# A change to a kernel

A Trainium2 kernel in raw Bass for eight cores. Each change is traced through the code before it is run; then its result is given, and at the end why.

## The inputs

From the reference program:

~~~python
D_MODEL = 2048
BATCH = 8
SEQ = 2048
DEPTH = 1
MEM_LEN = 256
CONV_WIDTH = D_MODEL // 4
CONV_GROUPS = 8
CONV_K = 3
DIFF_WIDTH = D_MODEL // 2
DIFF_VDIM = 128
DIFF_HALF = 64
DIFF_HEADS = DIFF_WIDTH // DIFF_VDIM
MEM_WIDTH = D_MODEL // 4
MEM_HEADS = 4
MEM_HEAD_DIM = MEM_WIDTH // MEM_HEADS
MIX_WIDTH = CONV_WIDTH + DIFF_WIDTH + MEM_WIDTH
IN_SPLITS = [CONV_WIDTH, CONV_WIDTH, CONV_WIDTH,
             DIFF_WIDTH, DIFF_WIDTH, DIFF_WIDTH, MEM_WIDTH]
IN_WIDTH = sum(IN_SPLITS)
ROT_DIM = DIFF_HALF // 4
ROPE_THETA = 500000.0
FFN_HIDDEN = -(-(8 * D_MODEL) // (3 * 256)) * 256
Q_BLOCK = 128
EPS = 1e-6
kernel_name = "hybrid_conv_diffattn_memxattn_layer"
def setup_inputs(seed: int = 0) -> dict:
    key = jax.random.key(seed)
    ks = jax.random.split(key, 26)
    f32 = jnp.float32
    L, D = DEPTH, D_MODEL
    def nrm(k, shape, scale):
        return jax.random.normal(k, shape, f32) * scale
    def gain(k, shape):
        return 1.0 + 0.05 * jax.random.normal(k, shape, f32)
    x = jax.random.normal(ks[0], (BATCH, SEQ, D), f32)
    mem = jax.random.normal(ks[1], (BATCH, MEM_LEN, D), f32)
    offsets = jax.random.randint(ks[2], (BATCH, 1), 0, 4096, dtype=jnp.int32)
    positions = offsets + jnp.arange(SEQ, dtype=jnp.int32)[None, :]
    return {
        "x": x,
        "mem": mem,
        "positions": positions,
        "g_mix": gain(ks[3], (L, D)),
        "g_mem": gain(ks[4], (L, D)),
        "w_in": nrm(ks[5], (L, D, IN_WIDTH), D ** -0.5),
        "conv_w": nrm(ks[6], (L, CONV_K, CONV_WIDTH), CONV_K ** -0.5),
        "g_conv_out": gain(ks[7], (L, CONV_WIDTH)),
        "g_dq": gain(ks[8], (L, DIFF_HALF)),
        "g_dk": gain(ks[9], (L, DIFF_HALF)),
        "lam_q1": nrm(ks[10], (L, DIFF_HALF), 0.1),
        "lam_k1": nrm(ks[11], (L, DIFF_HALF), 0.1),
        "lam_q2": nrm(ks[12], (L, DIFF_HALF), 0.1),
        "lam_k2": nrm(ks[13], (L, DIFF_HALF), 0.1),
        "g_sub": gain(ks[14], (L, DIFF_VDIM)),
        "w_mem_kv": nrm(ks[15], (L, D, 2 * MEM_WIDTH), D ** -0.5),
        "g_mq": gain(ks[16], (L, MEM_HEAD_DIM)),
        "g_mk": gain(ks[17], (L, MEM_HEAD_DIM)),
        "g_mem_out": gain(ks[18], (L, MEM_WIDTH)),
        "w_o": nrm(ks[19], (L, MIX_WIDTH, D), MIX_WIDTH ** -0.5),
        "g_ffn": gain(ks[20], (L, D)),
        "w_gate": nrm(ks[21], (L, D, FFN_HIDDEN), D ** -0.5),
        "w_up": nrm(ks[22], (L, D, FFN_HIDDEN), D ** -0.5),
        "w_down": nrm(ks[23], (L, FFN_HIDDEN, D), FFN_HIDDEN ** -0.5),
    }
~~~

## The kernel

This version passes the check below. Parts that the changes do not touch are left out, as marked.

~~~python
import contextlib
import itertools
import numpy as np
import concourse.bass as bass
import concourse.mybir as mybir
from concourse.bass_utils import run_bass_kernel_spmd
F32 = mybir.dt.float32
BF16 = mybir.dt.bfloat16
I32 = mybir.dt.int32
AF = mybir.ActivationFunctionType
ALU = mybir.AluOpType
AX = mybir.AxisListType
ENGS = ("pe", "act", "dve", "pool", "sp")
S = 2048
D = 2048
NT = 16
KC = 16
HID = 5632
NHC = 44
NU = 4
UC = 11
# ... lines 22 to 28 stand in the diff
    def __init__(self, name, alone=False):
        self.name = name
        self.w = None
        self.r = {}
        self.alone = alone
class Op:
    __slots__ = ("eng", "fn", "waits", "signal", "tick", "dma", "pos")
    def __init__(self, eng, fn):
        self.eng = eng
        self.fn = fn
        self.waits = []
        self.signal = False
        self.tick = None
        self.dma = None
        self.pos = None
class Prog:
    def __init__(self, nc):
        self.nc = nc
        self.streams = {e: [] for e in ENGS}
        self.waited = {e: {} for e in ENGS}
        self.dma_count = {}
        self.final_tokens = []
    def _add_wait(self, o, eng, t):
        wd = self.waited[eng]
        if t[0] == "c":
            if t[1] == eng and eng == "pe":
                return
            if wd.get(t[1], -1) >= t[2]:
                return
            wd[t[1]] = t[2]
            self.streams[t[1]][t[2]].signal = True
            o.waits.append(t)
        else:
            if wd.get(("d", t[1]), -1) >= t[2]:
# ... lines 63 to 100 left out
    def settle(self, eng, bufs):
        o = Op(eng, None)
        o.pos = len(self.streams[eng])
        for b in bufs:
            if b.w is not None:
                self._add_wait(o, eng, b.w)
            for t in b.r.values():
                self._add_wait(o, eng, t)
        self.streams[eng].append(o)
    def emit(self):
        nc = self.nc
        fin_waits = list(self.final_tokens)
# ... lines 113 to 121 left out
        with contextlib.ExitStack() as es:
# ... lines 123 to 126 left out
            def run(ename, eng):
# ... lines 128 to 140 left out
                if ename == "sp":
# ... lines 142 to 159 left out
            def _(eng):
                run("sp", eng)
# ... lines 162 to 165 left out
        mult = 2 if dtype in (F32, I32) else 1
# ... lines 167 to 172 left out
class SlotPool:
    def __init__(self, P, name, slots, loads):
        self.P = P
        self.name = name
        self.slots = slots
        self.bufs = [Buf("%s%d" % (name, i)) for i in range(len(slots))]
        self.loads = loads
        self.next = 0
        self.free = list(range(len(slots)))
        self.where = {}
        self.pump()
    def pump(self):
        while self.free and self.next < len(self.loads):
            si = self.free.pop(0)
            key, fn = self.loads[self.next]
            self.next += 1
            o_ap, i_ap = fn(self.slots[si])
            self.P.op("pool", lambda e, o_ap=o_ap, i_ap=i_ap: e.dma_start(out=o_ap, in_=i_ap),
                      writes=[self.bufs[si]], dma_key="%s%d" % (self.name, si))
            self.where[key] = si
    def get(self, key):
        si = self.where[key]
        return self.slots[si], self.bufs[si]
    def release(self, key):
        si = self.where.pop(key)
        self.free.append(si)
        self.pump()
GAP = -1.0
# ... lines 201 to 203 left out
def build():
# ... lines 205 to 217 left out
    with contextlib.ExitStack() as es:
        NAR = 106416
        arena_t = es.enter_context(nc.sbuf_tensor("arena", [128, NAR], BF16))
        ps = es.enter_context(nc.psum_tensor("ps", [128, 4096], F32))
        AR = Arena(arena_t[:, :], NAR)
        P = Prog(nc)
# ... lines 224 to 240 left out
        def run_due(force=False):
            i = 0
            while i < len(soon):
                if force or soon[i][0] <= tickno[0]:
                    soon.pop(i)[1]()
                    i = 0
                else:
                    i += 1
        def tick():
            tickno[0] += 1
            run_due()
        fbanks = [list(range(8))]
        def take():
            while not fbanks[0]:
                assert soon
                tick()
            return fbanks[0].pop(0)
        def give(b):
            fbanks[0].append(b)
# ... lines 260 to 293 left out
        bhT = [Buf("hT%d" % t) for t in range(NT)]
        NV = NT * 2 * 129
        QKTs, Vxs, setbase = [None, None], [None, None], [None, None]
        for s_ in (1, 0):
# ... lines 298 to 300 left out
            Vxs[s_] = AR.alloc(NV)[:, 0:NV].rearrange("p (t h d) -> p t h d", t=NT, h=2)
        bQs = [[Buf("Q%d_%d" % (s_, t)) for t in range(NT)] for s_ in range(2)]
        bVs = [[Buf("V%d_%d" % (s_, t)) for t in range(NT)] for s_ in range(2)]
# ... lines 304 to 309 left out
        bPT = [Buf("PT0"), Buf("PT1")]
# ... lines 311 to 320 left out
        brs = Buf("rs")
# ... lines 322 to 327 left out
        btts = [Buf("tt0")]
        bavss = [[Buf("av%d" % i) for i in range(4)] for _ in range(2)]
        bysb = [Buf("y0"), Buf("y1")]
        bmst = [Buf("mst0"), Buf("mst1")]
# ... lines 332 to 361 left out
        def xload(t):
            s_ = t % 3
            src = x_d[t * 128:(t + 1) * 128, :] if t < NT else mem_d[(t - NT) * 128:(t - NT + 1) * 128, :]
            P.op("sp", lambda e: e.dma_start(out=xs[s_], in_=src), writes=[bxs[s_]], dma_key="xs%d" % s_)
        def wl(blk, ui, k=16):
            n = 4096 // k
            P.op("pool", lambda e: e.dma_start(out=U[ui].rearrange("p (k n) -> p k n", k=k), in_=wmix_d[blk].rearrange("p (k n) -> p k n", k=k)),
                 writes=[bU[ui]], dma_key="w%d" % ui)
        xload(0)
        P.op("sp", lambda e: e.dma_start(out=posi, in_=pos_d), writes=[brope], dma_key="pos")
        P.op("sp", lambda e: e.dma_start(out=tmpc, in_=cst_d[:, NPC:NPC + 640]), writes=[btmpc], dma_key="cst1")
        P.op("sp", lambda e: e.dma_start(out=cst, in_=cst_d[:, 0:NPC]), writes=[bcst], dma_key="cst")
        xload(1)
        xload(2)
        for blk, ui in ((6, 0), (7, 1), (8, 2)):
            wl(blk, ui)
# ... lines 378 to 386 left out
        dve(lambda e: e.memset(Vxs[0][:, :, :, 128:129], 1.0), [], bVs[0])
# ... lines 388 to 419 left out
        def rsqrt_act(dst, src, n, reads, writes):
            act(lambda e: e.activation(out=dst, in_=src, func=AF.Ln, scale=1.0 / n, bias=epsb), list(reads) + [beps], writes)
# ... lines 422 to 426 left out
        def trans_rows(xb_, bxb_, g_fm, dstT, dcols, bdst):
            for g in range(2):
# ... lines 429 to 441 left out
                yield 8 * T128
# ... lines 443 to 446 left out
        def mm_group(out, lhs, rhs, nk, reads, bk, cost, step):
            for k0 in range(0, nk, step):
# ... lines 449 to 455 left out
                yield cost * (min(nk, k0 + step) - k0)
# ... lines 457 to 467 left out
        def head_norm(bk, si, gain, ng, nd, rope_t):
# ... lines 469 to 475 left out
            def h2():
                rsqrt_act(st8[:, 8:8 + ng], st8[:, 0:ng], float(nd), [bst8[si]], [bst8[si]])
                if rope_t is not None:
# ... lines 479 to 485 left out
                    pool(lambda e: e.tensor_tensor(out=a3.rearrange("p g (s f) -> p g s f", s=2), in0=t3[:, :, 0:16].rearrange("p g (s f) -> p g s f", s=2), in1=cb, op=ALU.mult), [btmp[si], brope, brs], [ba, brs])
                    pool(lambda e: e.tensor_tensor(out=b3[:, :, 0:8], in0=t3[:, :, 8:16], in1=sn, op=ALU.mult), [btmp[si], brope], [bb1])
                    pool(lambda e: e.tensor_tensor(out=b3[:, :, 8:16], in0=t3[:, :, 0:8], in1=sp_, op=ALU.mult), [btmp[si], brope], [bb2])
                    pool(lambda e: e.tensor_tensor(out=t3[:, :, 0:16], in0=a3, in1=b3, op=ALU.add), [ba, bb1, bb2], [btmp[si], brs])
# ... lines 490 to 492 left out
                                              in1=st8[:, 8:8 + ng].unsqueeze(2).to_broadcast([128, ng, nd]), op=ALU.mult), [btmp[si], bst8[si]], [bqb[si]])
                done.append(1)
            done = []
            after(1, h1)
            return done
        def mid_tr(keep=1):
            if len(pend_tr) > keep:
                f, rd = pend_tr.pop(0)
                while not rd:
                    tick()
                bk = take()
                f(bk, 0)
                give(bk)
                yield 4 * T128
        def proj_tile(hp, t, uqk, uv):
            s_ = hp % 2
            QKT, Vx = QKTs[s_], Vxs[s_]
            tsl = slice(t * 128, (t + 1) * 128)
            si = tcnt[0] % 2
            tcnt[0] += 1
            wq, wv = wpair(uqk), w16(uv)
            bk = take()
            mg = mm_group(bank(bk), lambda kc: hT[:, kc, tsl], lambda kc: wq[:, :, kc, :], 16, [bU[uqk], bU[uqk + 1], bhT[t]], bk, T512, 4)
            for _ in range(3):
                yield next(mg)
            yield from mid_tr()
            yield from mg
            rd = head_norm(bk, si, c_gqk, 8, 64, t)
            pend_tr.append((lambda b_, off: qk_tail(QKT[:, :, tsl], bQs[s_][t], si, b_, off), rd))
            bk = take()
            yield from mm_group(bank(bk, 256), lambda kc: hT[:, kc, tsl], lambda kc: wv[:, kc, :], 16, [bU[uv], bhT[t]], bk, T256, 8)
            act(lambda e: e.activation(out=Vx[:, t, :, 0:128], in_=bank(bk, 256).rearrange("p (h d) -> p h d", h=2), func=AF.Copy), [PB[bk]], [bVs[s_][t]])
            give(bk)
        def flush_tr():
            while pend_tr:
# ... lines 528 to 537 stand in the diff
        bcstg = [Buf("cstg0"), Buf("cstg1")]
        bssq = [Buf("ssq%d" % g) for g in range(4)]
        braw = [[Buf("raw%d_%d" % (j, g)) for g in range(4)] for j in range(4)]
        bmixd = [[Buf("mixd%d_%d" % (c, g)) for g in range(4)] for c in range(12)] + [[[Buf("mixd%d_%d" % (c, g)) for g in range(8)] for c in range(12, 13)][0]]
        mixT = hT
        bMT = [[Buf("mixT%d_%d" % (g, c)) for c in range(4)] for g in range(4)]
        pend_sq = [None]
        def mix_load(tg):
            P.settle("sp", bhT[4 * tg:4 * tg + 4])
            tsl = slice(tg * 512, (tg + 1) * 512)
            P.op("sp", lambda e: e.dma_start(out=mixT[:, 0:3, tsl], in_=raw_d[0:3, :, tsl].rearrange("c p t -> p c t")),
                 reads=[braw[k][tg] for k in range(3)], writes=[bMT[tg][0]], dma_key="mx0_%d" % tg)
            P.op("sp", lambda e: e.dma_start(out=mixT[:, 4:10, tsl], in_=mix_d[4:10, :, tsl].rearrange("c p t -> p c t")),
                 reads=[bmixd[k][tg] for k in range(4, 10)], writes=[bMT[tg][2]], dma_key="mx1_%d" % tg)
            P.op("sp", lambda e: e.dma_start(out=mixT[:, 12:16, tsl], in_=mix_d[12:16, :, tsl].rearrange("c p t -> p c t")),
                 reads=bmixd[12][2 * tg:2 * tg + 2], writes=[bMT[tg][3]], dma_key="mx2_%d" % tg)
        def conv_scale(tg):
            tsl = slice(tg * 512, (tg + 1) * 512)
            for j in range(4):
                b = bMT[tg][j // 3]
                dve(lambda e, j=j: e.scalar_tensor_tensor(out=mixT[:, j, tsl], in0=mixT[:, j, tsl], scalar=c_gconv[:, j:j + 1], in1=ssq[:, tg, :], op0=ALU.mult, op1=ALU.mult),
                    [b, bcst, bssq[tg]], [b])
        def conv_sq():
            if pend_sq[0] is not None:
                j, tg, i = pend_sq[0]
                pend_sq[0] = None
                bk = take()
                pe(lambda e: e.matmul(bank(bk), lhsT=onesb, rhs=sqc[i], start=True, stop=True), [bsqc[i], bones], [PB[bk]])
                if j == 0:
                    dve(lambda e: e.tensor_copy(ssq[:, tg, :], bank(bk)), [PB[bk]], [bssq[tg]])
                else:
                    dve(lambda e: e.tensor_tensor(out=ssq[:, tg, :], in0=bank(bk), in1=ssq[:, tg, :], op=ALU.add), [PB[bk], bssq[tg]], [bssq[tg]])
                give(bk)
                yield T512
# ... lines 572 to 575 left out
        def conv(j, ua, ub):
            wA, wB = w16(ua), w16(ub)
            for tg in range(4):
                tsl = slice(tg * 512, (tg + 1) * 512)
                rt = bhT[4 * tg:4 * tg + 4]
                i = tg % 2
                z = z2[i]
                zc = z[:, 16:528]
                c0 = 128 * (j % 2)
                bk = take()
                yield from mm_group(bank(bk), lambda kc: wA[:, kc, 0:128], lambda kc: hT[:, kc, tsl], 16, [bU[ua]] + rt, bk, T512, 4)
                act(lambda e, bk=bk: e.activation(out=uS, in_=bank(bk), func=AF.Copy), [PB[bk]], [buS])
                give(bk)
                bk = take()
                mg = mm_group(bank(bk), lambda kc: wA[:, kc, 128:256], lambda kc: hT[:, kc, tsl], 16, [bU[ua]] + rt, bk, T512, 4)
                yield next(mg)
                yield next(mg)
                yield from conv_sq()
                yield from mg
                if tg == 0:
                    pool(lambda e, z=z: e.memset(z[:, 0:16], 0.0), [], [bz2[i]])
                else:
                    dve(lambda e, z=z, zp=z2[1 - i]: e.tensor_copy(z[:, 14:16], zp[:, 526:528]), [bz2[1 - i]], [bz2[i]])
                dve(lambda e, bk=bk, zc=zc: e.tensor_tensor(out=zc, in0=bank(bk), in1=uS, op=ALU.mult), [PB[bk], buS], [bz2[i]])
                give(bk)
                dve(lambda e, zc=zc: e.tensor_scalar(out=y1, in0=zc, scalar1=c_convw[:, j, 2:3], scalar2=None, op0=ALU.mult), [bz2[i], bcst], [by1])
                dve(lambda e, z=z: e.scalar_tensor_tensor(out=y1, in0=z[:, 15:527], scalar=c_convw[:, j, 1:2], in1=y1, op0=ALU.mult, op1=ALU.add), [bz2[i], bcst, by1], [by1])
                dve(lambda e, z=z: e.scalar_tensor_tensor(out=y1, in0=z[:, 14:526], scalar=c_convw[:, j, 0:1], in1=y1, op0=ALU.mult, op1=ALU.add), [bz2[i], bcst, by1], [by1])
                bk = take()
                yield from mm_group(bank(bk), lambda kc: wB[:, kc, c0:c0 + 128], lambda kc: hT[:, kc, tsl], 16, [bU[ub]] + rt, bk, T512, 4)
                dve(lambda e, bk=bk: e.tensor_tensor(out=y1, in0=bank(bk), in1=y1, op=ALU.mult), [PB[bk], by1], [by1])
                give(bk)
                def c1(i=i, tsl=tsl, tg=tg):
                    act(lambda e: e.activation(out=sqc[i], in_=y1, func=AF.Square), [by1], [bsqc[i]])
                    if j < 3:
                        pool(lambda e: e.tensor_copy(cstg[i], y1), [by1], [bcstg[i]])
                        P.op("sp", lambda e: e.dma_start(out=raw_d[j][:, tsl], in_=cstg[i]), reads=[bcstg[i]], writes=[braw[j][tg]], dma_key="raw%d" % i)
                    else:
                        P.settle("pool", bhT[4 * tg:4 * tg + 4])
                        pool(lambda e: e.tensor_copy(mixT[:, 3, tsl], y1), [by1], [bMT[tg][1]])
                        mix_load(tg)
                    pend_sq[0] = (j, tg, i)
                after(2, c1)
        def conv_flush():
            for _ in range(4):
                yield GAP
            yield from conv_sq()
        conv_bufs = bz2 + [buS, by1] + bsqc + bcstg + bssq
# ... lines 624 to 626 left out
        def attn(hp, mem=None):
            s_ = hp % 2
            QKT, Vx = QKTs[s_], Vxs[s_]
            steps = [(hh, g, s) for hh in range(2) for g in range(8) for s in range(g + 1)]
            def qk(i, hh, g, s):
# ... lines 632 to 641 left out
                pe(f, [bQs[s_][2 * g], bQs[s_][2 * g + 1], bQs[s_][2 * s], bQs[s_][2 * s + 1]], [PB[sp_], PB[sp_ + 1]])
            def pv(i, hh, g, s):
# ... lines 644 to 657 left out
                pe(f, [bPT[i % 2], bVs[s_][2 * s], bVs[s_][2 * s + 1]], [PB[4], PB[5]])
            def finish(h, gp, par):
                if not fbanks[0]:
# ... lines 661 to 670 left out
                pe(tr, [bysb[par], bsm], [PB[bk]])
# ... lines 672 to 674 left out
                else:
                    dve(lambda e: e.tensor_copy(out=mst[par], in_=pvb[:, 0:512]), [PB[bk]], [bmst[par]])
                    P.op("sp", lambda e: e.dma_start(out=mix_d[mo][:, tsl], in_=mst[par]), reads=[bmst[par]], writes=[bmixd[mo][gp]], dma_key="mst%d" % par)
                give(bk)
            def epilogue(hh, g):
                h = 2 * hp + hh
# ... lines 681 to 683 left out
                av, bavs = avs[par], bavss[par]
# ... lines 685 to 691 left out
                dve(lambda e: e.tensor_tensor(out=t4, in0=o4, in1=r4, op=ALU.mult), ab + [bs], [btts[0]])
                dve(lambda e: e.scalar_tensor_tensor(out=av[:, 256 * od:256 * od + 256].rearrange("p (q d) -> p q d", q=2), in0=t4[:, :, 1, :], scalar=neglam, in1=t4[:, :, 0, :], op0=ALU.mult, op1=ALU.add),
                    [btts[0], blam], bavs[2 * od:2 * od + 2])
                for qt in range(2):
                    n = 2 * od + qt
                    dve(lambda e, n=n: e.scalar_tensor_tensor(out=junk, in0=av[:, n * 128:(n + 1) * 128], scalar=1.0, in1=av[:, n * 128:(n + 1) * 128], op0=ALU.mult, op1=ALU.mult, accum_out=st[:, 4 + n:5 + n]),
                        [bavs[n]], [btts[0], bs])
                if od:
# ... lines 700 to 702 left out
                    after(5, lambda: pool(lambda e: e.tensor_tensor(out=ysb[par].rearrange("p (n c) -> p n c", n=4), in0=av.rearrange("p (n c) -> p n c", n=4),
                                                                    in1=c_gsub.unsqueeze(1).to_broadcast([128, 4, 128]), op=ALU.mult), bavs + [bcst], [bysb[par]]))
                    after(9, lambda: finish(h, gp, par))
            rest = list(range(len(steps)))
# ... lines 707 to 717 left out
            while cur is not None:
# ... lines 719 to 722 left out
                act(lambda e, src=src, dst=dst, scale=scale: e.activation(out=dst, in_=src, func=AF.Exp, scale=scale), [PB[sp_], PB[sp_ + 1]], [bPT[i % 2]])
                if diag:
                    dm = PT[i % 2].rearrange("p (b c) -> p b c", b=4)[:, :, 0:128]
                    dve(lambda e, dm=dm: e.tensor_tensor(out=dm, in0=dm, in1=masknb.unsqueeze(1).to_broadcast([128, 4, 128]), op=ALU.min), [bPT[i % 2], bsm], [bPT[i % 2]])
                cur = nxt(i + 1)
                yield wt
# ... lines 729 to 731 left out
                while cur is None and mem is not None and mem.left():
                    yield 1.0
                    cur = nxt(i + 1)
                i += 1
        def phase(att, fill, rate):
            credit = 0.0
            done = False
            used = left = 0.0
            for w in att:
                tick()
                credit = min(credit + w * rate, 3 * rate)
                while credit > 0 and not done:
                    c = next(fill, None)
                    if c is None:
                        done = True
                    elif c < 0:
                        break
                    else:
                        tick()
                        credit -= c
                        used += c
            for c in fill:
                tick()
                left += max(c, 0)
            LOG.append((rate, used, left, credit))
        def chain_(*gs):
            for g in gs:
                if callable(g):
                    g()
                else:
                    yield from g
# ... lines 763 to 770 left out
        for t in range(NT):
            drain(trans_rows(xb[t % 2], bxb[t % 2], c_gmix, hT, slice(t * 128, (t + 1) * 128), bhT[t]))
            if t + 2 < NT + 2:
                norm_rows(xs[(t + 2) % 3], bxs[(t + 2) % 3], xb[t % 2], bxb[t % 2], stx[t % 2], bstx[t % 2])
                if t + 5 < NT + 2:
# ... lines 776 to 780 left out
            if t == 8:
                wl(20, 3)
            if t == 10:
                wl(21, 4)
            if t > 0:
                drain(proj_tile(0, t - 1, 0, 2))
        drain(trans_rows(xb[0], bxb[0], c_gmem, memT, slice(0, 128), bmemT))
        drain(proj_tile(0, NT - 1, 0, 2))
        drain(trans_rows(xb[1], bxb[1], c_gmem, memT, slice(128, 256), bmemT))
        for i in range(3):
            wl(9 + i, i)
        drain(flush_tr())
        run_due(True)
        P.settle("dve", bxs + [btmpc, blam, brope] + bxb)
        dve(lambda e: e.memset(Vxs[1][:, :, :, 128:129], 1.0), [], bVs[1] + bQs[1] + conv_bufs[:-4] + btts + bavss[0] + bavss[1] + bysb + bmst)
        fbanks[0] = [6, 7]
        sqmK = sqc[0][:, 0:256]
        rimK = uS[:, 0:256]
        def mem_k():
            for hm in range(4):
                ui = 3 + hm // 2
                w = w16(ui)
                c0 = 128 * (hm % 2)
                bk = take()
                yield from mm_group(bank(bk, 256), lambda kc: w[:, kc, c0:c0 + 128], lambda kc: memT[:, kc, :], 16, [bU[ui], bmemT], bk, T256, 8)
                act(lambda e, bk=bk: e.activation(out=sqmK, in_=bank(bk, 256), func=AF.Square), [PB[bk]], [bsqc[0]])
                yield GAP
                pe(lambda e, bk=bk: e.matmul(bank(bk, 256, 256), lhsT=onesb, rhs=sqmK, start=True, stop=True), [bsqc[0], bones], [PB[bk]])
                rsqrt_act(rimK, bank(bk, 256, 256), 128.0, [PB[bk]], [buS])
                dve(lambda e, bk=bk, hm=hm: e.scalar_tensor_tensor(out=KmT[:, hm * 256:(hm + 1) * 256], in0=bank(bk, 256), scalar=c_gmk, in1=rimK, op0=ALU.mult, op1=ALU.mult),
                    [PB[bk], buS, bcst], [bKmT])
                give(bk)
        def mem_v():
            for mt in range(2):
                for half in range(2):
                    w = w16(3 + half)
                    bk = take()
# ... lines 818 to 825 stand in the diff
        ybm = [AR.alloc(2 * 512) for _ in range(2)]
        c_gmq = AR.alloc(512, F32)
        c_gmo = AR.alloc(512, F32)
        st5 = [AR.alloc(16, F32) for _ in range(2)]
        assert AR.off <= conv_end
        mem_bufs = [bmemT] + conv_bufs[:-4]
        bgm = Buf("gm")
        bQmT = [[Buf("QmT%d_%d" % (a, b)) for b in range(2)] for a in range(2)]
        bym = [Buf("ym0"), Buf("ym1")]
        bybm = [Buf("ybm0"), Buf("ybm1")]
        bst5 = [Buf("st50"), Buf("st51")]
        SCM = float(128.0 ** -0.5)
        def qm_tile(t):
            si = tcnt[0] % 2
            tcnt[0] += 1
            tsl = slice(t * 128, (t + 1) * 128)
            wq = wpair(3)
            bk = take()
            mg = mm_group(bank(bk), lambda kc: hT[:, kc, tsl], lambda kc: wq[:, :, kc, :], 16, [bU[3], bU[4], bhT[t]], bk, T512, 4)
            for _ in range(3):
                yield next(mg)
            yield from mid_tr()
            yield from mg
            rd = head_norm(bk, si, c_gmq, 4, 128, None)
            g, n = t // 2, t % 2
            def f(b_, off):
                qk_tail(QmT[g % 2][:, :, n * 128:(n + 1) * 128], bQmT[g % 2][n], si, b_, off)
                MA.got.append(t)
            pend_tr.append((f, rd))
        class MemAtt:
            def __init__(self):
                self.got = []
                self.d2 = []
                self.d3 = []
# ... lines 860 to 865 left out
            def step(self, i):
# ... lines 867 to 887 left out
                return (512, SCM, False, lambda: pe(pv, [bPT[i % 2], bVm], [PB[4], PB[5]]), lambda: self.end(g, p), 1.0)
            def end(self, g, p):
# ... lines 890 to 893 left out
                dve(lambda e: e.reciprocal(st[:, 0:4].rearrange("p (q m) -> p q m", q=2), acc[:, :, :, 128]), ab, [bs])
                dve(lambda e: e.tensor_tensor(out=y.rearrange("p (q h d) -> p q h d", q=2, h=4)[:, :, 2 * p:2 * p + 2, :], in0=acc[:, :, :, 0:128],
                                              in1=st[:, 0:4].rearrange("p (q m) -> p q m", q=2).unsqueeze(3).to_broadcast([128, 2, 2, 128]), op=ALU.mult), ab + [bs], [by])
                if p == 0:
                    return
                def m1():
                    if g >= 2 and g - 2 not in self.d3:
                        after(1, m1)
                        return
                    after(3, m2)
                    for n in range(2):
                        act(lambda e, n=n: e.activation(out=yb[:, n * 512:(n + 1) * 512], in_=y[:, n * 512:(n + 1) * 512], func=AF.Square, accum_out=st[:, 4 + n:5 + n]), [by], [byb, bs])
                    rsqrt_act(st[:, 8:10], st[:, 4:6], 512.0, [bs], [bs])
                def m2():
                    self.d2.append(g)
                    after(4, m3)
                    for n in range(2):
                        dve(lambda e, n=n: e.scalar_tensor_tensor(out=yb[:, n * 512:(n + 1) * 512], in0=y[:, n * 512:(n + 1) * 512], scalar=st[:, 8 + n:9 + n], in1=c_gmo, op0=ALU.mult, op1=ALU.mult), [by, bs, bgm], [byb])
                def m3():
                    if not fbanks[0]:
                        after(1, m3)
                        return
                    bk = take()
                    pvb = bankb(bk)
                    def tr(e):
                        ins = None
                        for hm in range(4):
                            for n in range(2):
                                ins = e.transpose(pvb[:, (2 * hm + n) * 128:(2 * hm + n + 1) * 128], yb[:, n * 512 + hm * 128:n * 512 + (hm + 1) * 128], identb)
                        return ins
                    pe(tr, [byb, bsm], [PB[bk]])
                    dve(lambda e: e.tensor_copy(yb, pvb), [PB[bk]], [byb])
                    give(bk)
                    P.op("sp", lambda e: e.dma_start(out=mix_d[12:16, :, g * 256:(g + 1) * 256].rearrange("h p t -> p h t"), in_=yb.rearrange("p (h t) -> p h t", h=4)), reads=[byb], writes=[bmixd[12][g]], dma_key="mm%d" % k)
# ... lines 928 to 947 stand in the diff
        NSET0 = setbase[0]
        wo_w = {}
        s0u = [arena_t[:, NSET0 + 4096 * i:NSET0 + 4096 * (i + 1)] for i in range(3)]
        bs0u = [Buf("s0u%d" % i) for i in range(3)]
        def wlo(blk, ap, buf, key):
            P.op("pool", lambda e: e.dma_start(out=ap.rearrange("p (k n) -> p k n", k=8), in_=wmix_d[blk].rearrange("p (k n) -> p k n", k=8)), writes=[buf], dma_key=key)
        def to_conv():
            for e_ in ("act", "dve", "pool", "sp"):
                P.settle(e_, [bgm, bmemT] + bym + bybm + bst5 + bQmT[0] + bQmT[1])
        def wo_early():
            P.settle("dve", bsq + btmp + bqb)
# ... lines 959 to 971 stand in the diff
        rows = [arena_t[:, o:o + 4096].bitcast(F32) for o in (conv_end - 2 * 4096, conv_end - 3 * 4096, conv_end - 4096)]
        xb2 = [arena_t[:, scr_base:scr_base + 2048], arena_t[:, att_base - 512:att_base + 1536]]
        assert conv_end - 3 * 4096 >= att_base + 1536
# ... lines 975 to 987 stand in the diff
            return (idx, fn)
        def dl(idx):
            def fn(slot):
                return (slot.rearrange("p (k n) -> p k n", k=UC), wd_d[idx].rearrange("p (k n) -> p k n", k=UC))
# ... lines 992 to 1001 stand in the diff
            tg = t // 4
            row, br = rows[t % 3], brow[t % 3]
            def lhs(c):
                if c in (10, 11):
                    return mix3[:, c - 10, tsl]
                return mixT[:, c, tsl]
            bk = take()
            (wa, ba), (wb, bb) = WO[24 + cg], WO[28 + cg]
            drain(mm_group(bank(bk), lhs, lambda c: (wa if c < 8 else wb)[:, c % 8, :], 16, [ba, bb] + bMT[tg] + [bmix3[0][tg], bmix3[1][tg]], bk, T512, 16))
            dve(lambda e: e.tensor_tensor(out=row[:, cg * 512:(cg + 1) * 512], in0=bank(bk), in1=row[:, cg * 512:(cg + 1) * 512], op=ALU.add), [PB[bk], br], [br])
            give(bk)
        def wo_end(t):
            tsl = slice(t * 128, (t + 1) * 128)
            row, br = rows[t % 3], brow[t % 3]
            if t + 2 < NT:
                if t == 0:
                    conv_scale(3)
                    P.settle("sp", bssq)
                rload(t + 2)
            P.op("sp", lambda e: e.dma_start(out=run_d[tsl, :], in_=row), reads=[br], writes=brun[t], dma_key="rst%d" % (t % 3))
            norm_rows(row, br, xb2[t % 2], bxb2[t % 2], stx[t % 2], bstx[t % 2])
# ... lines 1023 to 1031 stand in the diff
        for t in range(2, NT):
            for cg in range(4):
                wo_mm(t, cg)
                if cg == 1:
                    if t == 2:
                        wo_tr(0)
                    wo_tr(t - 1)
            wo_end(t)
        AR.off = setbase[0]
        actT = AR.alloc(UC * S).rearrange("p (c t) -> p c t", c=UC)
        dslots = [AR.alloc(UC * 512) for _ in range(2)]
        sg = [AR.alloc(1024) for _ in range(2)]
        NSTG = 16
        assert conv_end - 16 * 1024 >= AR.off
        AR.off = conv_end - 16 * 1024
        rtf_ = [AR.alloc(512, F32) for _ in range(NSTG)]
        bactT = [Buf("actT0"), Buf("actT1")]
# ... lines 1049 to 1055 stand in the diff
        P.settle("act", brow)
        DP = SlotPool(P, "dn", dslots, [dl(i) for i in range(16)])
        dcnt = [0]
        for u in range(NU):
            for ci in range(UC):
                hc = u * UC + ci
                sgw, bg = GP.get(2 * hc)
                suw, bu = GP.get(2 * hc + 1)
                wg, wu = sgw.rearrange("p (k n) -> p k n", k=16), suw.rearrange("p (k n) -> p k n", k=16)
                for tb in range(2):
                    set_ = (ci * 2 + tb) % 2
                    b0 = 4 * set_
                    def mm(e, wg=wg, wu=wu, tb=tb, b0=b0):
                        ins = None
                        for (w, bo_) in ((wg, b0), (wu, b0 + 2)):
                            for kc in range(KC):
                                for hf in range(2):
                                    tsl = slice(tb * 1024 + hf * 512, tb * 1024 + (hf + 1) * 512)
                                    ins = e.matmul(bank(bo_ + hf), lhsT=w[:, kc, :], rhs=hT[:, kc, tsl], start=(kc == 0), stop=(kc == KC - 1))
# ... lines 1075 to 1080 stand in the diff
                GP.release(2 * hc)
                GP.release(2 * hc + 1)
            dst_d = out_d if u == NU - 1 else run_d
            steps = [(cg, t) for cg in range(4) for t in range(NT)]
            PF = 11
            def load(i):
                cg_, t_ = steps[i]
                s_ = (dcnt[0] + i) % NSTG
                rows_ = slice(t_ * 128, (t_ + 1) * 128)
                P.op("act", lambda e, s_=s_, rows_=rows_, cg_=cg_: e.dma_start(out=rtf_[s_], in_=run_d[rows_, cg_ * 512:(cg_ + 1) * 512]), reads=[brun[t_][cg_]], writes=[brtf[s_]], dma_key="rf%d" % s_)
            for i in range(PF):
                load(i)
            for i, (cg, t) in enumerate(steps):
                if t == 0:
                    sdw, bdw = DP.get(u * 4 + cg)
                    wdv = sdw.rearrange("p (k n) -> p k n", k=UC)
                rsl = slice(t * 128, (t + 1) * 128)
                s = (dcnt[0] + i) % NSTG
                bk = (dcnt[0] + i) % 8
                if i + PF < len(steps):
                    load(i + PF)
                def mm(e, bk=bk, wdv=wdv, rsl=rsl):
                    ins = None
                    for ci in range(UC):
                        ins = e.matmul(bank(bk), lhsT=actT[:, ci, rsl], rhs=wdv[:, ci, :], start=(ci == 0), stop=(ci == UC - 1))
                    return ins
                pe(mm, [bdw, bactT[t // 8]], [PB[bk]])
                dve(lambda e, bk=bk, s=s: e.tensor_tensor(out=rtf_[s], in0=bank(bk), in1=rtf_[s], op=ALU.add), [PB[bk], brtf[s]], [brtf[s]])
                P.op("sp", lambda e, s=s, rsl=rsl, cg=cg, dst_d=dst_d: e.dma_start(out=dst_d[rsl, cg * 512:(cg + 1) * 512], in_=rtf_[s]), reads=[brtf[s]], writes=[brun[t][cg]],
                     dma_key="ow%d" % s, final=(u == NU - 1))
                if t == NT - 1:
                    DP.release(u * 4 + cg)
            dcnt[0] += len(steps)
        P.emit()
# ... lines 1115 to 1119 left out
def _prep_weights(w_in, w_mem_kv, w_o, w_gate, w_up, w_down):
# ... lines 1121 to 1126 left out
    for hp in range(4):
        for base in (1536, 2560, 3584):
            blocks.append(_blkA(w_in, base + r(hp * 256, (hp + 1) * 256)))
# ... lines 1130 to 1133 left out
    for half in range(2):
        for cg in range(4):
            sub = w_o[half * 1024:(half + 1) * 1024, cg * 512:(cg + 1) * 512]
# ... lines 1137 to 1140 left out
    for hc in range(NHC):
        wgu[2 * hc] = _blkA(w_gate, r(hc * 128, (hc + 1) * 128))
        wgu[2 * hc + 1] = _blkA(w_up, r(hc * 128, (hc + 1) * 128))
    wd = np.empty((16, 128, UC * 512), np.float32)
    for u in range(NU):
        for cg in range(4):
            sub = w_down[u * UC * 128:(u + 1) * UC * 128, cg * 512:(cg + 1) * 512]
            wd[u * 4 + cg] = sub.reshape(UC, 128, 512).transpose(1, 0, 2).reshape(128, UC * 512)
# ... lines 1149 to 1168 left out
def kernel(x, mem, positions, g_mix, g_mem, w_in, conv_w, g_conv_out, g_dq, g_dk,
# ... lines 1170 to 1189 left out
    res = run_bass_kernel_spmd(nc, in_maps, core_ids=list(range(8)))
    return np.stack([r["out"] for r in res.results], 0).astype(np.float32)
~~~

## The check

Each version is built for the chip and then run in the instruction-level simulator with its race detector on. The run must end, and the outputs must be finite and agree with the reference within bounds. A version can fail by a data race, a semaphore race, a deadlock, NaN or inf, wrong values, a read of memory that it has not written, or a refusal by the build. The simulator fills memory that was never written with NaN and refuses most reads of bytes that still belong to an earlier tile.

## Change 1, to the kernel above

~~~diff
--- before.py
+++ after.py
@@ -22,7 +22,7 @@
 EPS = 1e-6
 LAM_INIT = 0.2
 NCST = 2372
-RATE = (1.42, 1.75, 1.82, 1.73)
+RATE = (1.62, 1.6, 1.82, 1.73)
 LOG = []
 class Buf:
     __slots__ = ("name", "w", "r", "alone")
@@ -528,10 +528,11 @@
                 for _ in range(5 if len(pend_tr) == 1 else 1):
                     yield GAP
                 yield from mid_tr(0)
-        def proj(hp, uqk, uv):
-            for t in range(NT):
+        def proj(hp, uqk, uv, t0=0, t1=NT):
+            for t in range(t0, t1):
                 yield from proj_tile(hp, t, uqk, uv)
-            yield from flush_tr()
+            if t1 == NT:
+                yield from flush_tr()
         bz2 = [Buf("z0"), Buf("z1")]
         buS, by1 = Buf("uS"), Buf("y1")
         bsqc = [Buf("sqc0"), Buf("sqc1")]
@@ -818,8 +819,6 @@
                     yield from mm_group(bank(bk, 256), lambda kc: memT[:, kc, mt * 128:(mt + 1) * 128], lambda kc: w[:, kc, :], 16, [bU[3 + half], bmemT], bk, T256, 8)
                     act(lambda e, bk=bk, mt=mt, half=half: e.activation(out=Vm4[:, mt, 2 * half:2 * half + 2, 0:128], in_=bank(bk, 256).rearrange("p (h d) -> p h d", h=2), func=AF.Copy), [PB[bk]], [bVm])
                     give(bk)
-        phase(attn(0), chain_(mem_k(), lambda: (wl(22, 3), wl(23, 4)), proj(1, 0, 2), lambda: [wl(12 + i, i) for i in range(3)],
-                              mem_v(), lambda: (wl(18, 3), wl(19, 4))), RATE[0])
         AR.off = cb_
         QmT = [AR.alloc(4 * 256).rearrange("p (h t) -> p h t", h=4) for _ in range(2)]
         ym = [AR.alloc(2 * 512, F32) for _ in range(2)]
@@ -928,20 +927,27 @@
                     self.d3.append(g)
                 after(2, m1)
         MA = MemAtt()
-        def qm_all():
+        def qm_init():
             for e_ in ("act", "dve", "sp"):
                 P.settle(e_, mem_bufs)
             P.op("sp", lambda e: e.dma_start(out=c_gmq, in_=cst_d[:, 1348:1860]), writes=[bgm], dma_key="gmq")
             P.op("sp", lambda e: e.dma_start(out=c_gmo, in_=cst_d[:, 1860:2372]), writes=[bgm], dma_key="gmo")
+        def qm_first():
+            for t in range(4):
+                yield from qm_tile(t)
+            yield from flush_tr()
+        def qm_rest():
             for t in range(NT):
-                while MA.n < 2 * (t // 2) - 2:
-                    yield GAP
-                yield from qm_tile(t)
-                if t < NT - 1:
-                    yield from proj_tile(2, t, 0, 2)
-            wl(0, 3)
-            wl(4, 4)
-            yield from proj_tile(2, NT - 1, 0, 2)
+                yield from proj_tile(2, t, 0, 2)
+                if t + 4 < NT:
+                    while MA.n < 2 * ((t + 4) // 2) - 2:
+                        yield GAP
+                    yield from qm_tile(t + 4)
+                if t + 4 == NT - 1:
+                    wl(0, 3)
+                    wl(4, 4)
+            for i in range(3):
+                wl(15 + i, i)
             yield from flush_tr()
             while MA.n < 16:
                 yield GAP
@@ -959,13 +965,15 @@
             P.settle("pool", bQs[0] + bVs[0])
             for i, blk in enumerate((24, 28, 25)):
                 wlo(blk, s0u[i], bs0u[i], "s0u%d" % i)
-        phase(attn(1, MA), chain_(qm_all(), lambda: [wl(15 + i, i) for i in range(3)]), RATE[1])
+        phase(attn(0), chain_(mem_k(), lambda: (wl(22, 3), wl(23, 4)), proj(1, 0, 2, 0, 6), mem_v(), lambda: (wl(18, 3), wl(19, 4)), proj(1, 0, 2, 6),
+                              lambda: [wl(12 + i, i) for i in range(3)], qm_init, qm_first()), RATE[0])
+        phase(attn(1, MA), qm_rest(), RATE[1])
         run_due(True)
-        phase(attn(2), chain_(proj(3, 0, 2), lambda: (to_conv(), wl(2, 0), wl(5, 1), wl(3, 2)), conv(0, 3, 4), lambda: wl(1, 3)), RATE[2])
+        to_conv()
+        phase(attn(2), chain_(conv(0, 3, 4), lambda: wl(1, 3), proj(3, 0, 2), lambda: (wl(2, 0), wl(5, 1), wl(3, 2))), RATE[2])
         wo_early()
         phase(attn(3), chain_(conv(1, 3, 4), lambda: (wl(29, 3, 8), wl(26, 4, 8)), conv(2, 0, 1), lambda: wl(30, 0, 8),
                               conv(3, 2, 1), lambda: (wl(27, 1, 8), wl(31, 2, 8)), conv_flush()), RATE[3])
-        run_due(True)
         v8 = lambda a: a.rearrange("p (k n) -> p k n", k=8)
         WO = {24: (v8(s0u[0]), bs0u[0]), 28: (v8(s0u[1]), bs0u[1]), 25: (v8(s0u[2]), bs0u[2]), 29: (v8(U[3]), bU[3]), 26: (v8(U[4]), bU[4]),
               30: (v8(U[0]), bU[0]), 27: (v8(U[1]), bU[1]), 31: (v8(U[2]), bU[2])}
@@ -975,13 +983,12 @@
         brow = [Buf("row%d" % i) for i in range(3)]
         bxb2 = [Buf("xb2%d" % i) for i in range(2)]
         brun = [[Buf("run%d_%d" % (t, c)) for c in range(4)] for t in range(NT)]
-        tail_bufs = [brs] + conv_bufs[:-4] + btts + bavss[0] + bavss[1] + bysb + bmst + bPT
+        tail_bufs = [brs] + btts + bavss[0] + bavss[1] + bysb + bmst + bPT
         for e_ in ("sp", "act", "pool", "dve"):
-            P.settle(e_, tail_bufs)
+            P.settle(e_, conv_bufs[:-4])
         AR.off = setbase[1]
         gslots = [AR.alloc(2048) for _ in range(6)]
         assert AR.off <= setbase[0]
-        P.settle("pool", bQs[1] + bVs[1])
         def gl(idx):
             def fn(slot):
                 return (slot.rearrange("p (k n) -> p k n", k=16), wgu_d[idx].rearrange("p (k n) -> p k n", k=16))
@@ -992,10 +999,7 @@
             return (idx, fn)
         def rload(t):
             P.op("sp", lambda e: e.dma_start(out=rows[t % 3], in_=x_d[t * 128:(t + 1) * 128, :]), writes=[brow[t % 3]], dma_key="row%d" % (t % 3))
-        fbanks[0] = list(range(8))
         rload(0)
-        rload(1)
-        GP = SlotPool(P, "g", gslots, [gl(i) for i in range(88)])
         bhf = bhT
         def wo_mm(t, cg):
             tsl = slice(t * 128, (t + 1) * 128)
@@ -1023,9 +1027,17 @@
         def wo_tr(t):
             P.settle("dve", bMT[t // 4])
             drain(trans_rows(xb2[t % 2], bxb2[t % 2], c_gffn, hT, slice(t * 128, (t + 1) * 128), bhf[t]))
-        for t in range(2):
-            for cg in range(3):
-                wo_mm(t, cg)
+        for cg in range(3):
+            wo_mm(0, cg)
+        run_due(True)
+        fbanks[0] += list(range(6))
+        for e_ in ("sp", "act", "pool", "dve"):
+            P.settle(e_, tail_bufs)
+        rload(1)
+        P.settle("pool", bQs[1] + bVs[1] + brow[:2])
+        GP = SlotPool(P, "g", gslots, [gl(i) for i in range(88)])
+        for cg in range(3):
+            wo_mm(1, cg)
         for t in range(2):
             wo_mm(t, 3)
             wo_end(t)
@@ -1049,7 +1061,7 @@
         bsg = [Buf("sg0"), Buf("sg1")]
         brtf = [Buf("rf%d" % i) for i in range(NSTG)]
         wo_bufs = bs0u + bU
-        wo_tr(NT - 1)
+        fbanks[0] = [4, 5]
         for e_ in ("act", "dve", "pool"):
             P.settle(e_, wo_bufs + bmix3[0] + bmix3[1] + bxb2)
         P.settle("sp", brow)
@@ -1075,6 +1087,9 @@
                         return ins
                     pe(mm, [bg, bu] + bhf[8 * tb:8 * tb + 8], [PB[b0], PB[b0 + 1], PB[b0 + 2], PB[b0 + 3]])
                     s = set_
+                    if hc == 0 and tb == 0:
+                        wo_tr(NT - 1)
+                        P.settle("act", bxb2)
                     act(lambda e, b0=b0, s=s: e.activation(out=sg[s], in_=ps[:, 512 * b0:512 * b0 + 1024], func=AF.Silu), [PB[b0], PB[b0 + 1]], [bsg[s]])
                     dve(lambda e, b0=b0, s=s, ci=ci, tb=tb: e.tensor_tensor(out=actT[:, ci, tb * 1024:(tb + 1) * 1024], in0=ps[:, 512 * (b0 + 2):512 * (b0 + 2) + 1024], in1=sg[s], op=ALU.mult),
                         [PB[b0 + 2], PB[b0 + 3], bsg[s]], [bactT[tb]])
~~~

### Trace

1. Hunks in order.
 - `RATE`: the first two fill rates, 1.42→1.62 and 1.75→1.6.
 - `proj`: gains `t0, t1` and flushes only when `t1 == NT`.
 - `phase(attn(0), ...)`: moved below `MA`. The chain is now mem_k, proj tiles 0-5, mem_v, proj tiles 6-15, loads 12-14, `qm_init`, `qm_first`. Touches U0-U4, QmT, the area at `cb_`.
 - `qm_all` splits into `qm_init`, `qm_first` (tiles 0-3) and `qm_rest` (four tiles ahead). Touches QmT parity, U3/U4, `MA.n`.
 - Phase 2: `to_conv()` comes first, then conv(0), then proj(3). The `run_due(True)` after phase 3 is removed.
 - Tail: settles split into `conv_bufs[:-4]` and `tail_bufs`. `wo_mm(0, 0..2)` runs on banks 6, 7 before `run_due`; banks 0-5 are then added, then `rload(1)` and the g slots.
 - FFN: `fbanks[0] = [4, 5]`; `wo_tr(15)` moves behind the first gate/up group, with `P.settle("act", bxb2)`.

2. Weights in phase 0. mem_k reads U3, U4 (blocks 20, 21). `wl(22, 3), wl(23, 4)` follow its last emission, and mem_v reads them through `w16(3 + half)`. `wl(18, 3), wl(19, 4)` follow mem_v, and only `qm_tile` reads them. Projection tiles 0-15 read U0-U2 (blocks 9-11), and blocks 12-14 load only after tile 15. Each load names `writes=[bU[ui]]`, so it waits for the readers. Closed.

3. Does the missing flush after tile 5 lose a transpose? `mid_tr(keep=1)` leaves two entries after tile 5 (tiles 4 and 5, si 0 and 1). mem_v neither appends nor moves `tcnt`. Tile 6 (si 0) pops tile 4 in its `mid_tr` before its `head_norm` is emitted. Tile 15 ends with the flush, because `t1=NT` by default. Closed.

4. Does `qm_init`, now inside phase 0, overwrite live bytes? The area at `cb_` overlays memT and the conv buffers. The last users are mem_v (memT) and mem_k (`sqmK`, `rimK`), both emitted earlier. `P.settle(e_, mem_bufs)` makes act, dve and sp wait before the sp loads of `c_gmq` and `c_gmo`. Attention scratch was already live beside this area in phase 1, so attn(0)'s epilogues are disjoint from it. `attn(0)` has `mem=None`, so nothing consumes QmT yet. `chain_` calls `qm_init` as a callable and iterates `qm_first()`.

5. QmT parity and a build-time livelock. Tiles 0-3 fill g=0 in QmT[0] and g=1 in QmT[1], then flush, so `got` holds 0-3.
 - t=0: proj(2,0), wait for MA.n ≥ 2·2−2 = 2, qm(4) goes to QmT[0]. Both steps of g=0 are then emitted, so its reads precede the write.
 - t=2: qm(6), g=3, needs MA.n ≥ 4, reachable with tiles 0-3.
 - t=4: qm(8), g=4, needs 6, so tiles 4 and 5 must be transposed. At most two entries pend and the newest are proj(4) and qm(7), so both are.
 - t=11: qm(15), g=7, needs 12, i.e. g≤5, tiles ≤11; these are transposed.
 - t=12..15: projection only. The final flush delivers tile 15 if it still pends, and then `while MA.n < 16`.
 `while cur is None and mem is not None and mem.left(): yield 1.0` keeps attention yielding until memory steps are exhausted. No livelock is visible; the selection inside `nxt` is left out.

6. U3/U4 at t=11: `wl(0, 3)` and `wl(4, 4)` follow `yield from qm_tile(t + 4)` for tile 15, the last reader of blocks 18 and 19. `wl(15+i, i)` comes after proj_tile(2,15). The `flush_tr` after it reads qb, not U. Closed.

7. Set 0 in phase 1: proj(2) rewrites QKTs[0] and Vxs[0] after attn(0) is fully emitted. Same-tile reads are tracked by `bQs[0]` and `bVs[0]`. The ones column at 128 is untouched, since the copy writes `0:128`.

8. Phase 2. `run_due(True)` empties m1/m2/m3 before `to_conv()`, so QmT, ym, ybm and st5 have their last accessors recorded, the `mm` DMA included. act, dve, pool and sp wait; PE writes only PSUM. conv(0) uses U3=block 0, U4=block 4. `wl(1, 3)` follows; proj(3) reads U0-U2 (15-17), then blocks 2, 5, 3 replace them. In phase 3 conv(1,3,4), conv(2,0,1) and conv(3,2,1) find the same blocks as before.

9. Does proj(3) between conv(0) and conv(1) damage state? `pend_sq[0] = (0, 3, 1)` waits with `sqc[1]`; proj(3) touches sq, tmp, qb and rs. ssq is settled for sp only before `rload(2)`, which places it in rows[2] near `conv_end`, away from projection scratch. conv(1) calls `conv_sq` in its first trip, before its own tg=1 writes `sqc[1]`. hT is overwritten only at j=3, in phase 3. `wo_early` still follows the last projection. Closed.

10. Tail, before `run_due`. conv_flush gives four GAPs, so c1 (due after two ticks) has run. `rload(0)` writes conv_end−8192..−4096. The mem area takes 2048+4096+2048+2048+64 = 10304 elements from `cb_` and must end by conv_end, so row 0 begins at or above cb_+2112, clear of attention scratch lying below `cb_`. Row 1 begins at conv_end−12288, which can reach below `cb_`; `rload(1)` indeed comes after the `tail_bufs` settle.

11. Does `wo_mm(0, ...)` read a mix3 column not yet written? It needs `bmix3[0][0], bmix3[1][0]`, gp=0. With steps in list order, the final epilogue is hh=1, g=7 (gp=3). The gp=2 one came 15 attention steps earlier (7+8), longer than `after(9, ...)`. Thus only gp=3 pends, and it is first read by tile 12, after `run_due(True)`. The body of `nxt` is left out; the printed `steps` list ascends.

12. Banks: phase 3 ends with 6 and 7 free, and `wo_mm` takes and gives one at a time. Banks 0-5 join after the deferred work; their scores and accumulators are tracked in `PB`. The Trainium skill's PSUM page forbids two engines in one bank and quadrant at once; PB reads and writes carry those waits. The g slots take 6·2048 = 12288 elements in set 1, behind `P.settle("pool", bQs[1] + bVs[1] + brow[:2])`.

13. FFN start. Group hc=0, tb=0 uses banks 0-3 and reads `bhf[0:8]`, so tile 15 is not needed. `wo_tr(15)` takes from 4, 5. tb=1 uses banks 4-7 and reads `bhf[8:16]`, after the write to `bhf[15]`. `P.settle("dve", bMT[3])` still precedes the hT overwrite.

14. Is xb2[1] overwritten before that late transpose? The new bytes are actT 22528, dslots 11264, sg 2048 (35840 from setbase[0]) and rtf at conv_end−16384. DP loads are issued on pool before `wo_tr(15)`. xb2[1] starts at att_base−512. Set 0 is 8192+4128 = 12320 elements, and the settle list says five U slots (20480), mix3 (4096) and xb2[0] (2048) share the region behind it. If they sit in that order, xb2[1] starts near 38944, past 35840. The base lines are left out. It may fall in the rtf range: those first writes are act-queue DMAs, behind `P.settle("act", bxb2)`. sg is written by act after the same settle. No overwrite is shown.

15. Deadlock: every new wait names an operation already emitted, so the queues follow one topological order.

16. Weighing. No fault was found on printed lines. The riskiest new access is the late transpose from xb2[1] beside the early down-weight loads, closed by the extent sum in step 14 and `P.settle("act", bxb2)`. Second is tile 0's early output product, closed by the ascending `steps`. Both lean a little on omitted layout or ordering lines. A pass is forecast.

Verdict before the run: it passes the check (chance of passing: 82 in 100).

### Result

The version passed the check. It also gave the right result on a Trainium2 chip.

## Why change 1 passed

A near version failed with a data race:

~~~text
RaceCondition: Single-core race (core 0)
WRITE(arena) without proper synchronization with prior op WRITE(arena) that updates d_row1 to 16, but this WRITE only waited on d_row1 >= 0. The prior op is SDMA packets on HWDGE queue of SP (qSPDynamicHW) engines 0,1,2,3,4,5,6,7,8,9,10,11,12,13,14,15 (#80 on engine 0).
Prior Instruction I-26781 :  SP DMACopy out=[dt.float32@arena_set+46256:[[53208, 128], [1, 2048]]] in=[dt.float32@x_set+262144:[[2048, 128], [1, 2048]]] queue=qSPDynamicHW mode=Copy oob_is_err=True cce_op=AluOpType.bypass single_packet=False ant_dge_precooked=True  update:S[d_row1]+=16
[cut]
~~~

From that version to this one:

~~~diff
--- before.py
+++ after.py
@@ -1001,5 +1001,4 @@
             P.op("sp", lambda e: e.dma_start(out=rows[t % 3], in_=x_d[t * 128:(t + 1) * 128, :]), writes=[brow[t % 3]], dma_key="row%d" % (t % 3))
         rload(0)
-        rload(1)
         bhf = bhT
         def wo_mm(t, cg):
@@ -1035,4 +1034,5 @@
         for e_ in ("sp", "act", "pool", "dve"):
             P.settle(e_, tail_bufs)
+        rload(1)
         P.settle("pool", bQs[1] + bVs[1] + brow[:2])
         GP = SlotPool(P, "g", gslots, [gl(i) for i in range(88)])
~~~

The fragile place is row 1's load beside attention(3)'s unfinished tail. The message puts that DMA at float32 column 46256, so bf16 columns 92512 to 96607. This is `conv_end - 3 * 4096`, which gives conv_end = 104800.

In the near version `rload(1)` stood directly after `rload(0)`, behind only the settle on `conv_bufs[:-4]`. `run_due(True)` came later and could still emit the deferred epilogue: the Pool multiply into `ysb[par]`, then `finish`. Part of the epilogue and the branch of `finish` for these heads are left out; `wo_mm` reads their chunks 10 and 11 from `mix3`, so the printed copy into `mst[par]` is probably not the one they take. The printed multiply writes under the name `bysb`, not `brow[1]`, so it carries no wait on `d_row1`. The message says exactly this: a later arena write "only waited on d_row1 >= 0". The second instruction is cut, so one of these deferred scratch writes is the likely partner.

Here `run_due(True)` first emits them, the loop over `tail_bufs` makes sp wait for their accessors, and only then does `rload(1)` issue.

The deciding rule comes from the code. `Prog` derives waits from `Buf` names, and a settle covers only accesses already emitted, so an alias under another name needs the last old access emitted, then a settle or an operation that names the old `Buf`, then the new write. `rload(0)` may stay early: its row lies in columns 96608 to 100703, inside the former memory and conv area.

The trace in hindsight. The forecast was right. Step 10 decided it: it placed row 1 at conv_end−12288, saw that it can reach below `cb_`, and closed it by the `tail_bufs` settle ahead of `rload(1)`. It left unsaid that the settle works only because `run_due(True)` precedes it. Step 16 ranked the late transpose as the riskiest access, whereas the near run failed at row 1. The sums 10304, 12288, 35840 and 38944 recount correctly. Step 14 rested on a guessed layout order for xb2[1], and steps 5 and 11 on the unprinted `nxt` and memory step. The pass shows that the simulator found no fault in any of these on this build, and the chip run gave the right result, but neither prints the layout.

To carry over. When a load into reused scratch is moved ahead in a kernel that defers work in closures and tracks hazards by buffer name, check that every deferred writer and reader of those bytes is already emitted and then settled on the loading queue.
